# A change to a kernel

A Trainium2 kernel in raw Bass. Each change is traced through the code before it is run; then its result is given, and at the end why.

## The inputs

From the reference program:

~~~python
D_MODEL = 2048
BATCH = 1
SEQ = 256
DEPTH = 2
HEAD_DIM = 128
MLA_HEADS = 4
MLA_Q_LORA = 512
MLA_KV_LORA = 256
MLA_NOPE = 128
MLA_ROPE = 64
MLA_V = 128
FOX_HEADS = 4
NSA_HEADS = 8
NSA_KV_GROUPS = 2
NSA_GQA = NSA_HEADS // NSA_KV_GROUPS
NSA_CMP_LEN = 32
NSA_CMP_STRIDE = 16
NSA_CMP_HIDDEN = 512
NSA_SLC_BLOCK = 64
NSA_TOPK = 16
NSA_WINDOW = 512
NSA_SLC_Q_BLOCK = 64
W_MLA = MLA_HEADS * MLA_V
W_FOX = FOX_HEADS * HEAD_DIM
W_NSA = NSA_HEADS * HEAD_DIM
D_MIX = W_MLA + W_FOX + W_NSA
NSA_KV = NSA_KV_GROUPS * HEAD_DIM
IN_SPLITS = (MLA_Q_LORA, MLA_KV_LORA, MLA_ROPE,
             W_FOX, W_FOX, W_FOX, FOX_HEADS,
             W_NSA, NSA_KV, NSA_KV, NSA_KV, NSA_KV, NSA_KV, NSA_KV, 3 * NSA_HEADS)
IN_COLS = sum(IN_SPLITS)
Q_BLOCK = 128
ROPE_THETA = 500000.0
PARTIAL_ROT = HEAD_DIM // 4
D_FF = 4 * D_MODEL
MAX_POS_OFFSET = 1024
EPS = 1e-6
NEG = -1e30
BIG = 1e30
kernel_name = 'hybrid_mla_fox_nsa_block'
f32 = jnp.float32
~~~

The reference program's inputs, by name, type and shape:

~~~text
x: float32 [1, 256, 2048]
c: float32 [1, 2048]
positions: int32 [1, 256]
ada_w: float32 [2, 2048, 12288]
ada_b: float32 [2, 12288]
norm_mix: float32 [2, 2048]
norm_mlp: float32 [2, 2048]
w_in: float32 [2, 2048, 4956]
fox_b_f: float32 [2, 4]
mla_q_norm: float32 [2, 512]
mla_w_uq: float32 [2, 512, 768]
mla_kv_norm: float32 [2, 256]
mla_w_ukv: float32 [2, 256, 1024]
nsa_pos_k: float32 [2, 32, 128]
nsa_pos_v: float32 [2, 32, 128]
nsa_cmp_k_w1: float32 [2, 4096, 512]
nsa_cmp_k_w2: float32 [2, 512, 128]
nsa_cmp_v_w1: float32 [2, 4096, 512]
nsa_cmp_v_w2: float32 [2, 512, 128]
out_norm: float32 [2, 2048]
w_out: float32 [2, 2048, 2048]
mlp_w1: float32 [2, 2048, 8192]
mlp_w2: float32 [2, 8192, 2048]
final_norm: float32 [2048]
~~~

## The kernel

This version passes the check below. Parts that the changes do not touch are left out, as marked.

~~~python
import numpy as np
from contextlib import ExitStack
import concourse.bass as bass
from concourse import mybir
F32 = mybir.dt.float32
F32R = mybir.dt.float32r
I32 = mybir.dt.int32
ALU = mybir.AluOpType
ACT = mybir.ActivationFunctionType
AX = mybir.AxisListType
P = 128
D = 2048
SEQ = 256
LAYERS = 2
KT = D // P
FF = 4 * D
EPS = 1e-6
NEG = -1e30
MLA_SCALE = (128 + 64) ** -0.5
HEAD_SCALE = 128 ** -0.5
THETA = 500000.0
TWO_PI = 2 * np.pi
CHUNKS = {
# ... lines 24 to 31 left out
ORDER = []
# ... lines 33 to 42 left out
FRONT = len(ORDER)
assert FRONT == 158 and ORDER.count("cw1") == 32, FRONT
OUT_KT = [0, 2, 8, 10, 12, 14, 4, 6]
OUT_SPLIT = {0: "omla0", 2: "omla1", 4: "ofox0", 6: "ofox1", 8: "onsa0", 10: "onsa1", 12: "onsa2", 14: "onsa3"}
SUPERS = 4
MLP_LEN = SUPERS * 64
LAYER = FRONT + MLP_LEN
RING = 4
ALL = LAYERS * LAYER
def mlp_order():
    out = []
    for b in range(4):
        for ch in range(3):
            out += [(0, ch)] * 2
    out += [(0, ch) for ch in range(3, 8) for p in range(8)]
    return out + [(s, ch) for s in range(1, SUPERS) for ch in range(8) for p in range(8)]
PIECES = []
# ... lines 60 to 65 left out
def acc_of(chunk):
    return CHUNKS[chunk][3] if type(chunk) is str else (8 * chunk[0] + chunk[1]) % 3
LAST_PIECE, ACC_USE = {}, {}
# ... lines 69 to 74 left out
UNITS = [("mla", h) for h in range(4)] + [("slc", 7), ("win", 7)] + \
        [("slc", 0), ("slc", 1), ("slc", 2), ("win", 0), ("win", 1), ("win", 2)] + \
        [("slc", h) for h in range(3, 7)] + [("win", h) for h in range(3, 7)] + [("fox", h) for h in range(4)]
NU = len(UNITS)
UNIT_NO = {u: i for i, u in enumerate(UNITS)}
SLOTS = [0, 1, 2, 3, 4, 5, None, None] + list(range(6, 20)) + [None, None] + list(range(20, 24)) + [None, None]
SLOT_AT = [62, 65, 68, 71, 74, 77, 80, 83] + [95, 97, 99, 101, 103, 105, 109, 110, 112, 113, 114, 115, 117, 118] + \
          [120, 121] + [128, 129, 131, 133, 135, 137]
assert len(SLOTS) == len(SLOT_AT)
NQ_T = {0: "nqa0", 1: "nqa0", 2: "nqa1", 3: "nqb0", 4: "nqb0", 5: "nqb1", 6: "nqb1", 7: "nq7"}
PE_PRE, PE_POST, SIDE = {}, {}, {}
T_NO, T_BANK = {}, {}
ADA_BLOCKS = []
def side(Q, step, prio):
    SIDE.setdefault(Q, []).append((prio, len(SIDE[Q]), step))
def t_step(l, at, name, side_at, bank=0, prio=2, pre=False):
    (PE_PRE if pre else PE_POST).setdefault(at, []).append(("T", l, name))
    T_BANK[l, name] = bank
    side(side_at, ("T", l, name), prio)
def spread(n, first, last, skip=()):
    at = [q for q in range(first, last + 1) if q not in skip]
    return [at[(i * len(at)) // n] for i in range(n)]
def ada_block(l, kind, b, at):
    block = len(ADA_BLOCKS)
    ADA_BLOCKS.append((l, kind, b))
    for i, q in enumerate(at):
        if q is not None:
            side(q, ("ada", 16 * block + i), 5)
    return block
# ... lines 104 to 122 left out
for l in range(LAYERS):
    F = l * LAYER
    M = F + FRONT
# ... lines 126 to 158 left out
    side(F + 93, ("forget2", l), 3)
    side(F + 101, ("hpre", l, 1), 1)
    steps = [(24, "cq0"), (25, "cq1"), (26, "ckv0"), (27, "kr"), (30, "nq7"), (31, "kcT"), (36, "vcT"), (37, "ks"),
             (38, "uq0n"), (39, "uq0r"), (42, "uq1n"), (43, "uq1r"), (50, "k0"), (56, "kw"), (58, "k1"), (76, "hid0"),
             (81, "kcmp"), (91, "nqa0"), (92, "nqa1"), (96, "cum"), (102, "hid1"), (105, "nqb0"), (106, "nqb1"),
             (107, "vcmp"), (108, "vrep"), (112, "csc"), (113, "fq0"), (114, "fq1"), (115, "cpt"), (118, "co0"),
             (119, "co1"), (120, "co2"), (121, "co3"), (122, "omla0"), (123, "omla1"), (124, "fk0"), (125, "fk1"),
             (126, "onsa0"), (127, "onsa1"), (128, "onsa2"), (129, "onsa3"), (132, "gta0"), (133, "gta1"),
             (138, "gta2"), (139, "gta3"), (142, "ofox0"), (143, "ofox1")]
    for part in range(3):
        PE_POST.setdefault(F + 109 + part, []).append(("csc", l, part))
    def block_at(la, kind, b, first, last, name):
        at = spread(16, first, last, cw1_at)
        ada_block(la, kind, b, at)
        if name:
            steps.append((at[-1] - F, name))
    if l == 0:
        block_at(0, "M", 0, 22, 55, "adaM0")
        block_at(0, "G", 0, 57, 87, "adaG0")
        block_at(0, "G", 1, 90, 113, "adaG1")
        block_at(0, "M", 1, 115, 130, "adaM1")
        block_at(0, "M", 2, 132, 147, "adaM2")
    else:
        block_at(1, "G", 0, F + 4, F + 30, "adaG0")
        block_at(1, "G", 1, F + 40, F + 110, "adaG1")
        block_at(1, "H", 0, F + 118, F + 142, None)
        steps += [(146, "gtm0"), (147, "gtm1")]
    steps = [s for i, s in sorted(enumerate(steps), key=lambda e: (e[1][0], e[0]))]
    for q, name in steps:
        t_step(l, F + q, name, F + q + 3)
    for s, q in enumerate(SLOT_AT):
        PE_POST.setdefault(F + q, []).append(("slot", l, s))
        side(F + q + 3, ("slot", l, s), 3)
        side(F + q + 4, ("exp", l, s), 1)
    side(F + 86, ("rms", l, "omla"), 4)
    side(F + 125, ("rms", l, "onsa"), 4)
    side(F + 141, ("rms", l, "ofox"), 4)
    side(F + 40, ("cw2", l), 4)
    side(F + 143, ("bias", l), 4)
    for j in range(4):
# ... lines 199 to 214 left out
    mlp_steps = []
    for (s, j), at in u_t.items():
# ... lines 217 to 219 left out
    blocks = []
    if l == 0:
        blocks.append((0, "M", 3, -10, 10, "adaM3"))
        blocks.append((0, "H", 0, 12, 28, None))
        mlp_steps += [(29, "gtm0", 0), (30, "gtm1", 0)]
    blocks.append((l, "H", 1, 34 if l == 0 else 12, 53, None))
    mlp_steps += [(54, "gtm2", 0), (55, "gtm3", 1)]
    if l == 0:
        for i in range(8):
            kind, b = ("A", i) if i < 4 else ("M", i - 4)
            blocks.append((1, kind, b, 58 + 24 * i, 58 + 24 * i + 20, f"next{kind}{b}"))
    for la, kind, b, first, last, name in blocks:
        at = spread(16, M + first, M + last, range(M - 3, M + 3))
        ada_block(la, kind, b, at)
        if name:
            mlp_steps.append((at[-1] - M, name, 0))
    mlp_steps = [s for i, s in sorted(enumerate(mlp_steps), key=lambda e: (e[1][0], e[0]))]
    for q, name, bank in mlp_steps:
        t_step(l, M + q, name, M + q + 3, bank)
    for s in range(SUPERS):
        for j in range(4):
            q = M + 64 * s + 8 * (4 + j) + 10
            if s < SUPERS - 1 or j < 3:
                side(q, ("resid", l, (s, 4 + j), j), 3)
                if s == SUPERS - 1:
                    side(q + (2 if j < 2 else 1), ("square", l + 1, "n1", j), 4)
                    if l == LAYERS - 1:
                        side(q + 3, ("gain", j), 4)
border(ALL, LAYERS - 1, (SUPERS - 1, 7), LAYERS, "n1")
for Q in SIDE:
    SIDE[Q] = [step for prio, i, step in sorted(SIDE[Q], key=lambda e: e[:2])]
BORDERS = [FRONT, LAYER, LAYER + FRONT, ALL]
HALF_NO = {(0, "wo3"): 1, (0, (SUPERS - 1, 7)): 2, (1, "wo3"): 3, (1, (SUPERS - 1, 7)): 4}
PACKS = 2
T_COUNT = [PACKS, 0]
# ... lines 255 to 261 left out
SPLIT_KINDS = ("n1_", "n2_", "cq0", "cq1", "ckv0", "kcT", "vcT", "ofox", "omla", "onsa", "u0_", "u1_", "u2_", "u3_")
SPLIT_NO, X_NO, RESIDUALS = {}, {}, 0
# ... lines 264 to 277 left out
DVE_ORDER = [("ada", n) for n in range(16)] + DVE_ORDER
assert [n for k, n in DVE_ORDER if k == "ada"] == list(range(16 * len(ADA_BLOCKS))), "tiles out of order"
TILES = 16 * len(ADA_BLOCKS)
FIRST_RING = 8
FIRST_TILES = 64
BLOCK_NO = {b: i for i, b in enumerate(ADA_BLOCKS)}
def ada_of(l, name):
    if name[:4] == "next":
        return BLOCK_NO[1, name[4], int(name[5])]
    if name[:3] == "ada":
        return BLOCK_NO[l, name[3], int(name[4])]
    return BLOCK_NO[l, "H", int(name[3]) // 2]
COLUMNS_NO = {}
# ... lines 291 to 293 left out
ADA_LAST = {}
# ... lines 295 to 300 left out
DVE_AT = {e: i for i, e in enumerate(DVE_ORDER)}
LOADS = []
# ... lines 303 to 312 left out
Y_SLOT, Y_NO, Y_BEFORE = {}, {}, {}
# ... lines 314 to 327 left out
Y_LAST_T = {"cq": "cq1", "ckv": "kr", "kc": "kcT", "vc": "ks", "uq0": "uq0r", "uq1": "uq1r", "vs": "kw", "kv0": "k0",
            "kv1": "k1", "nqa": "nqa1", "nqb": "nqb1", "fq": "fq1", "fk": "fk1"}
Y_LAST_SPLIT = {"cq": "cq1", "ckv": "ckv0"}
# ... lines 331 to 335 left out
RMS = [(0, "n1", None)]
# ... lines 337 to 339 left out
GAINS = 54
G_MIX, G_MLP, G_OUT, G_Q, G_KV = 0, 16, 32, 48, 52
def trunk(nc, x, c, positions, inv_freq, ada_w, ada_b, norm_mix, norm_mlp, w_in, fox_b_f, mla_q_norm, mla_w_uq,
          mla_kv_norm, mla_w_ukv, nsa_pos_k, nsa_pos_v, cmp_k_w1, cmp_k_w2, cmp_v_w1, cmp_v_w2,
          out_norm, w_out, mlp_w1, mlp_w2, final_norm, out):
    with ExitStack() as ctx:
        def sb(name, shape, dt=F32):
            return ctx.enter_context(nc.sbuf_tensor(name, shape, dt))
        def sem(name):
            return ctx.enter_context(nc.semaphore(name))
        X = sb("X", [P, 2, D])
# ... lines 351 to 355 left out
        ada_acc = sb("ada_acc", [P, 1024])
        ybuf = sb("ybuf", [P, 2, 2, 512])
        arena = sb("arena", [P, 12544])
        ident, ones, tri, causal = sb("ident", [P, P]), sb("ones", [P, P]), sb("tri", [P, P]), sb("causal", [P, P])
        gcols = sb("gcols", [P, LAYERS * GAINS + KT])
        bcols = sb("bcols", [P, LAYERS, 96])
        posT = sb("posT", [P, LAYERS, 2, 32])
        ada_A, ada_M = sb("ada_A", [P, 2, 16]), sb("ada_M", [P, 2, 16])
        scale_A, scale_M, gate_cols = sb("scale_A", [P, KT]), sb("scale_M", [P, KT]), sb("gate_cols", [P, KT])
# ... lines 365 to 372 left out
        Rsel = sb("Rsel", [32, P])
        I2 = sb("I2", [64, 32])
        bmask = sb("bmask", [P, 8])
        small = sb("small", [P, 176])
        ss, ms, rstd, mhalf = small[:, 0:2], small[:, 2:4], small[:, 4:6], small[:, 6:8]
        pos_f = small[:, 8:10]
        nmax = small[:, 16:24].rearrange("p (u b) -> p u b", u=4)
        psums = small[:, 24:32].rearrange("p (u b) -> p u b", u=4)
        fac = small[:, 32:34]
        lf = small[:, 40:48].rearrange("p (m h) -> p m h", m=2)
        lfa = small[:, 48:56].rearrange("p (m h) -> p m h", m=2)
        lfb = small[:, 56:64].rearrange("p (m h) -> p m h", m=2)
        gates = small[:, 64:112].rearrange("p (m h r) -> p m h r", m=2, h=8)
        cmx, csum = small[:, 112:128], small[:, 128:144]
        ss4 = small[:, 144:152].rearrange("p (m j) -> p m j", m=2)
        SS = {name: small[:, 152 + 2 * i:154 + 2 * i] for i, name in enumerate(("cq", "ckv", "omla", "onsa", "ofox"))}
        def area(at, n):
            return arena[:, at:at + n]
        MQ, O_MLA = area(0, 1024).rearrange("p (h t) -> p h t", h=4), area(0, 1024).rearrange("p (h m n) -> p h m n", h=4, m=2)
        MQR, MKR = area(1024, 512).rearrange("p (a t) -> p a t", a=2), area(1536, 256)
        junk_mla = area(1024, 512).rearrange("p (h n) -> p h n", h=4)
        cs, cpt = area(1024, 256), area(1280, 256).rearrange("p (m q) -> p m q", m=2)
        vcmp = arena[0:32, 1536:1664]
        MK = area(1792, 1024).rearrange("p (h t) -> p h t", h=4)
        hpre, hid = arena[0:64, 1792:2304], area(2304, 128).rearrange("p (j r) -> p j r", j=4)
        hx, ht, kcmp = area(2432, 128), area(2560, 128), area(2688, 32)
        FK = area(1792, 1024).rearrange("p (h t) -> p h t", h=4)
        MV = area(2816, 1024).rearrange("p (m n) -> p m n", m=2)
        VBD = area(2816, 1024).rearrange("p (h n) -> p h n", h=8)
        FV = area(2816, 1024).rearrange("p (m n) -> p m n", m=2)
        GTM = area(1792, 2048)
        KS, KW = (area(3840 + 512 * i, 512).rearrange("p (g t) -> p g t", g=2) for i in range(2))
        VS, VW = (area(4864 + 512 * i, 512).rearrange("p (m n) -> p m n", m=2) for i in range(2))
        junk_o = [area(3840, 1024), area(4864, 1024)]
        NQ = area(5888, 2048).rearrange("p (h t) -> p h t", h=8)
        GTA, FNB = area(5888, 2048), area(5888, 2048)
        blk = area(7936, 1024).rearrange("p (l r) -> p l r", l=32)
        ONSA = area(7936, 2048).rearrange("p (h m n) -> p h m n", h=8, m=2)
        ONSA_T = area(7936, 2048).rearrange("p (h t) -> p h t", h=8)
# ... lines 412 to 414 left out
        FQ, O_FOX = area(11520, 1024).rearrange("p (h t) -> p h t", h=4), area(11520, 1024).rearrange("p (h m n) -> p h m n", h=4, m=2)
        first_raw = area(0, FIRST_RING * 1024).rearrange("p (r n) -> p r n", r=FIRST_RING)
        uflat = [uT_hi[:, :, :].rearrange("p k t -> p (k t)"), uT_lo[:, :, :].rearrange("p k t -> p (k t)")]
        BLK = [u[:, 1536:1536 + 33 * 64] for u in uflat]
        rows = ybuf[:, :, :, :].rearrange("p b m n -> p (b m) n")[:, :, 0:P]
        c_rows = ybuf[0:KT, 0, 0, P:2 * P]
        pair = ctx.enter_context(nc.psum_tensor("pair", [P, 2, 512], F32))
        acc = [ctx.enter_context(nc.psum_tensor(f"acc{i}", [P, 2, 512], F32)) for i in range(2)] + [pair]
        bank_S = pair[:, 0, :].rearrange("p (a t) -> p a t", a=4)
        bank_PT = pair[:, 1, :].rearrange("p (a t) -> p a t", a=4)
        bank_T = ctx.enter_context(nc.psum_tensor("bank_T", [P, 2, SEQ], F32))
        bank_O = ctx.enter_context(nc.psum_tensor("bank_O", [P, 2, SEQ], F32))
        BANKS = [bank_T, bank_O]
        FLAT = [b[:, :, :].rearrange("p a t -> p (a t)") for b in BANKS]
# ... lines 429 to 435 left out
        t_full, t_free = [sem("t_full"), sem("o_full")], [sem("t_free"), sem("o_free")]
# ... lines 437 to 456 left out
        def t_no(l, name):
            return T_NO[l, name]
        def t_is_free(l, name):
            return t_free[T_BANK[l, name]], T_NO[l, name] + 1
        def t_is_full(l, name):
            return t_full[T_BANK[l, name]], T_NO[l, name] + 1
        def chunk_done(l, chunk):
            return LAST_PIECE[l, chunk] + 1
        def acc_out(l, chunk):
            return acc_free[acc_of(chunk)], ACC_USE[l, chunk] + 1
        def split_value(l, name):
            return SPLIT_NO[l, name] + 1
        def y_value(l, name):
            return y_full[Y_SLOT[l, name]], Y_NO[l, name] + 1
        def y_slot(l, name):
            return ybuf[:, Y_SLOT[l, name]]
        def y_half(l, name, t):
            return ybuf[:, Y_SLOT[l, name], :, 256 * t:256 * t + 256]
        def rms_no(l, name, m=None):
            return RMS.index((l, name, m))
        def sums_no(l, name):
            return 10 * l + 2 * ("cq", "ckv", "omla", "onsa", "ofox").index(name) + 2
        def quarter(l, name):
            m = "ab".index(name[3])
            return ybuf[:, Y_SLOT[l, f"{name[:2]}y0{name[3]}"], m, :].rearrange("p (k t) -> p k t", k=4)
        def gains(l, at, n):
            return gcols[:, l * GAINS + at:l * GAINS + at + n]
        def unit(l, u):
            return l * NU + u + 1
        def free_y(eng, l, name):
            before = Y_BEFORE[l, name]
            if before is not None and before[0] == l and before[1] in Y_LAST_T:
                eng.wait_ge(*t_is_full(l, Y_LAST_T[before[1]]))
                if before[1] in Y_LAST_SPLIT:
                    eng.wait_ge(split_done, split_value(l, Y_LAST_SPLIT[before[1]]))
# ... lines 492 to 547 left out
            def link(ins):
                nonlocal n
                n += 1
                ins.then_inc(pool_own, 1)
                pool.wait_ge(pool_own, n)
            def select(out_, fill, base, pattern, mult, op=ALU.is_ge):
                link(gp.affine_select(out=out_, in_=out_, compare_op=op, fill=fill, base=base, pattern=pattern,
                                      channel_multiplier=mult))
# ... lines 556 to 589 left out
        def _(act):
# ... lines 591 to 604 left out
            def hi(Q, n):
                act.wait_ge(raw_landed[Q % RING], 16 * (Q // RING + 1))
                if Q >= RING:
                    act.wait_ge(piece_used, Q - RING + 1)
                a.activation(w_hi[:, Q % RING, :, 0:n], w_raw[:, Q % RING, :, 0:n], ACT.Copy).then_inc(hi_done, 1)
            def x_squares(k, j, halves=(0, 1)):
                if k:
                    act.wait_ge(x_squared, 8 * k + 2 * j + halves[0])
                for m in halves:
                    a.activation(junk[m], X[:, m, 512 * j:512 * j + 512], ACT.Square, accum_out=ss4[:, m, j:j + 1]
                                 ).then_inc(x_squared, 1)
            def squares(l, name, srcs, junks):
                for m in range(2):
                    if junks[0] is junks[1] and m:
                        act.wait_ge(sumsq, sums_no(l, name) - 1)
                    a.activation(junks[m], srcs[m], ACT.Square, accum_out=SS[name][:, m:m + 1]).then_inc(sumsq, 1)
            def split_hi(l, name, v, dst, scales, shifts=None):
                bank, free = T_BANK[l, name], t_free[T_BANK[l, name]]
                act.wait_ge(*t_is_full(l, name))
                for k in range(2):
                    if shifts is None:
                        ins = a.activation(v[:, k, :], BANKS[bank][:, k, :], ACT.Copy, scale=scales[:, k:k + 1])
                    else:
                        ins = a.activation(v[:, k, :], BANKS[bank][:, k, :], ACT.Identity, scale=scales[:, k:k + 1],
                                           bias=shifts[:, k:k + 1])
                ins.then_inc(free, 1)
                act.wait_ge(*t_is_free(l, name))
                a.activation(dst, v, ACT.Copy).then_inc(v_hi, 1)
# ... lines 633 to 645 left out
            def turn_out(l, name, dst, n, scale=1.0):
                act.wait_ge(*t_is_full(l, name))
                a.activation(dst, FLAT[0][:, 0:n], ACT.Copy, scale=scale).then_inc(t_free[0], 1)
            def flat(ap):
                return ap.rearrange("p a t -> p (a t)")
# ... lines 651 to 723 left out
            def relu(l, s, j):
                act.wait_ge(piece_used, chunk_done(l, (s, j)))
                if j == 0 and s:
                    act.wait_ge(x_done, X_NO[l, (s - 1, 7)])
                if j >= 2:
                    act.wait_ge(split_done, split_value(l, f"u{s}_{2 * j - 3}"))
                a.activation(y_slot(l, (s, j)), acc[acc_of((s, j))][:, :, :], ACT.Relu
                             ).then_inc(y_full[Y_SLOT[l, (s, j)]], 1)
                act.wait_ge(*y_value(l, (s, j)))
                act.sem_inc(acc_free[acc_of((s, j))], 1)
            def slot(l, s):
                b = SLOTS[s - 1] if s >= 1 else None
                if b is not None:
                    act.wait_ge(s_pt, unit(l, b))
                    a.activation(PTb[:, b % 2, :], bank_PT[:, 0:3, :].rearrange("p a t -> p (a t)"), ACT.Copy
                                 ).then_inc(s_ptev, 1)
            def exps(l, s):
                u = SLOTS[s]
                if u is not None:
                    act.wait_ge(s_max, unit(l, u))
                    a.activation(Pb[:, u % 2, 0:128], bank_S[:, 0, :], ACT.Exp, bias=nmax[:, u % 4, 0:1],
                                 accum_out=psums[:, u % 4, 0:1])
                    a.activation(Pb[:, u % 2, 128:384], bank_S[:, 1:3, :].rearrange("p a t -> p (a t)"), ACT.Exp,
                                 bias=nmax[:, u % 4, 1:2], accum_out=psums[:, u % 4, 1:2]).then_inc(s_exp, 1)
# ... lines 748 to 794 left out
            def rms(l, name):
                last = {"omla": ("mla", 3), "onsa": ("win", 6), "ofox": ("fox", 3)}[name]
                act.wait_ge(s_oev, unit(l, UNIT_NO[last]))
                if name == "onsa":
                    act.wait_ge(*t_is_free(l, "co3"))
                    srcs = [ONSA[:, :, m, :] for m in range(2)]
                    junks = [j.rearrange("p (h n) -> p h n", h=8) for j in junk_o]
# ... lines 802 to 809 left out
            def hidden(l, j):
                act.wait_ge(piece_used, cw1_done(l, j))
                if j:
                    act.wait_ge(*t_is_full(l, "hid0"))
                    a.activation(hpre, acc[1][0:64, 1, :], ACT.Copy).then_inc(acc_free[1], 1)
                else:
                    a.activation(hpre, acc[1][0:64, 0, :], ACT.Copy).then_inc(hpre_done, 1)
            def cw1_done(l, j):
                at = [Q for Q in range(l * LAYER, l * LAYER + FRONT) if PIECES[Q][1] == "cw1"]
                return at[16 * j + 15] + 1
            def bias_rows(l):
                act.wait_ge(s_pv, unit(l, UNIT_NO["fox", 3]))
                act.dma_start(GTM, ada_b[l:l + 1, 5 * D:6 * D].broadcast_to([P, D])).then_inc(bias_landed, 16)
            def fill_first(j):
                free_y(act, 0, f"n1y{j}")
                act.wait_ge(rstd_done, rms_no(0, "n1") + 1)
                y = y_slot(0, f"n1y{j}")
                for m in range(2):
                    ins = a.activation(y[:, m, :], X[:, m, 512 * j:512 * j + 512], ACT.Copy, scale=rstd[:, m:m + 1])
                ins.then_inc(y_full[Y_SLOT[0, f"n1y{j}"]], 1)
            def result(m):
                act.wait_ge(rstd_done, rms_no(LAYERS, "n1", m) + 1)
                act.wait_ge(gain_done, 2)
                for j in range(2):
                    xs = X[:, m, 512 * j:512 * j + 512]
                    a.activation(xs, xs, ACT.Copy, scale=rstd[:, m:m + 1]).then_inc(out_act, 1)
            def after(Q):
                for step in SIDE.get(Q, []):
# ... lines 838 to 849 left out
                    elif kind == "forget":
                        act.wait_ge(fz, l + 1)
                        a.activation(lfb, lfb, ACT.Exp, scale=-1.0).then_inc(fe, 1)
                        act.wait_ge(fe, 2 * l + 1)
                        a.activation(lfb, lfb, ACT.Ln, bias=1.0).then_inc(fe, 1)
                    elif kind == "rms":
                        rms(l, step[2])
# ... lines 857 to 903 left out
        def _(dve):
# ... lines 905 to 907 left out
            def link(ins):
                nonlocal own
                own += 1
                ins.then_inc(dve_own, 1)
                dve.wait_ge(dve_own, own)
            def bc(ap, axis, n):
                ap = ap.unsqueeze(axis)
                shape = list(ap.shape)
                shape[axis] = n
                return ap.broadcast_to(shape)
            dve.wait_ge(t_full[0], 1)
            v.tensor_copy(gcols[:, LAYERS * GAINS:], FLAT[0][:, 0:KT]).then_inc(t_free[0], 1)
            dve.wait_ge(silu_e, 1)
            link(v.tensor_scalar_add(silu_c[:], silu_c[:], 1.0))
            link(v.reciprocal(silu_c[:], silu_c[:]))
            link(v.tensor_tensor(silu_c[:], silu_c[:], gcols[:, LAYERS * GAINS:], ALU.mult))
            def columns():
                dve.wait_ge(t_full[0], 2)
                n = LAYERS * GAINS
                v.tensor_copy(gcols[:, 0:n], FLAT[0][:, 0:n])
                v.tensor_copy(bcols[:, :, :].rearrange("p l c -> p (l c)"), FLAT[0][:, n:n + 192])
                v.tensor_copy(posT[:].rearrange("p l k s -> p (l k s)"), FLAT[0][:, n + 192:n + 192 + P]
                              ).then_inc(t_free[0], 1)
            def angles():
                dve.wait_ge(loaded, 48)
# ... lines 933 to 939 left out
                MAGIC = 1.5 * 2 ** 23
# ... lines 941 to 959 left out
            def ada_tile(n):
# ... lines 961 to 963 left out
                    dve.wait_ge(first_landed[n % FIRST_RING], 16 * (n // FIRST_RING + 1))
                else:
                    raw = ada_raw[:, n % 2, :]
                    dve.wait_ge(ada_landed[n % 2], 16 * ((n - FIRST_TILES) // 2 + 1))
                if kt == 0:
                    if n:
                        dve.wait_ge(ada_used, n)
                        dve.wait_ge(*t_is_full(*ADA_LAST[n // KT - 1]))
                    ins = v.tensor_scalar(ada_acc[:], raw, silu_c[:, 0:1], None, ALU.mult)
                else:
                    dve.wait_ge(ada_used, n)
                    ins = v.scalar_tensor_tensor(ada_acc[:], raw, silu_c[:, kt:kt + 1], ada_acc[:], ALU.mult, ALU.add)
                ins.then_inc(ada_used, 1)
            def ada_columns(l, name):
                la, kind, b = ADA_BLOCKS[ada_of(l, name)]
                if kind == "G":
                    dve.wait_ge(*t_is_full(l, name))
                    v.tensor_tensor(gate_cols[:, 8 * b:8 * b + 8], FLAT[0][:, 0:8],
                                    bcols[:, l, 32 + 8 * b:40 + 8 * b], ALU.add).then_inc(t_free[0], 1)
                    return
                cols, mul, at, first = (ada_A, scale_A, G_MIX, 0) if kind == "A" else (ada_M, scale_M, G_MLP, 48)
                bias = bcols[:, la, first:first + 32].rearrange("p (s k) -> p s k", s=2)[:, :, 4 * b:4 * b + 4]
                dve.wait_ge(*t_is_full(l, name))
                v.tensor_tensor(cols[:, :, 4 * b:4 * b + 4], FLAT[0][:, 0:8].rearrange("p (s k) -> p s k", s=2), bias,
                                ALU.add).then_inc(t_free[0], 1)
                dve.wait_ge(*t_is_free(l, name))
                v.scalar_tensor_tensor(mul[:, 4 * b:4 * b + 4], cols[:, 1, 4 * b:4 * b + 4], 1.0,
                                       gains(la, at + 4 * b, 4), ALU.add, ALU.mult).then_inc(columns_done, 1)
            def mean_square(l, name, width, sums):
                v.tensor_scalar(ms, sums, 1.0 / width, EPS, ALU.mult, ALU.add).then_inc(meansq, 1)
                dve.wait_ge(rstd_done, rms_no(l, name) + 1)
            def norm(l, name, m=None):
                k = 2 * l + (name == "n2")
                dve.wait_ge(x_squared, 8 * k + (7 if m == 0 else 8))
                cols = slice(0, 2) if m is None else slice(m, m + 1)
                link(v.tensor_reduce(ss[:, cols], ss4[:, cols, :], AX.X, ALU.add))
                v.tensor_scalar(ms[:, cols], ss[:, cols], 1.0 / D, EPS, ALU.mult, ALU.add).then_inc(meansq, 1)
                if k:
                    dve.wait_ge(rstd_done, rms_no(l, name, m) + 1)
            def gain(j):
                dve.wait_ge(x_squared, 16 * LAYERS + 2 * j + 2)
                if j == 0:
                    dve.wait_ge(fn_landed, 16)
                xs = X[:, :, 512 * j:512 * j + 512]
                v.tensor_tensor(xs, xs, bc(FNB[:, 512 * j:512 * j + 512], 1, 2), ALU.mult).then_inc(gain_done, 1)
            def result(m):
                dve.wait_ge(gain_done, 3)
                xs = X[:, m, 1024:1536]
                v.tensor_scalar(xs, xs, rstd[:, m:m + 1], None, ALU.mult).then_inc(out_dve, 1)
                xs = X[:, m, 1536:2048]
                v.scalar_tensor_tensor(xs, xs, rstd[:, m:m + 1], FNB[:, 1536:2048], ALU.mult, ALU.mult
                                       ).then_inc(out_dve, 1)
            def fill(l, which, j, half=None):
                name = f"{which}y{j}" + ("" if half is None else "ab"[half])
                free_y(dve, l, name)
                y = y_slot(l, name)
                for m in range(2) if half is None else (half,):
                    ins = v.tensor_scalar(y[:, m, :], X[:, m, 512 * j:512 * j + 512], rstd[:, m:m + 1], None, ALU.mult)
                ins.then_inc(y_full[Y_SLOT[l, name]], 1)
            def lo(Q, n):
                dve.wait_ge(hi_done, Q + 1)
                v.tensor_tensor(w_lo[:, Q % RING, :, 0:n], w_raw[:, Q % RING, :, 0:n],
                                w_hi[:, Q % RING, :, 0:n].bitcast(F32), ALU.subtract).then_inc(lo_done, 1)
            def rope(x1, x2, cs_, sn_, ta, tb):
                v.tensor_tensor(ta, x1, sn_, ALU.mult)
                v.tensor_tensor(tb, x2, sn_, ALU.mult)
                v.tensor_tensor(x1, x1, cs_, ALU.mult)
                link(v.tensor_tensor(x2, x2, cs_, ALU.mult))
                v.tensor_tensor(x1, x1, tb, ALU.subtract)
                return v.tensor_tensor(x2, x2, ta, ALU.add)
            def rope_heads(y, col, heads):
                hv = y[:, :, col:col + 128 * heads].rearrange("p m (h d) -> p m h d", h=heads)
                n = 2 * heads * 16
                ta = rope_a[:, 0:n].rearrange("p (m h f) -> p m h f", m=2, h=heads)
                tb = rope_b[:, 0:n].rearrange("p (m h f) -> p m h f", m=2, h=heads)
                cs_, sn_ = bc(cos[:, :, 0:32:2], 2, heads), bc(sin[:, :, 0:32:2], 2, heads)
                return rope(hv[:, :, :, 0:16], hv[:, :, :, 16:32], cs_, sn_, ta, tb)
            def scaled(l, name, width):
                y = y_slot(l, name)
                dve.wait_ge(sumsq, sums_no(l, name))
                mean_square(l, name, width, SS[name])
                for m in range(2):
                    last = v.tensor_scalar(y[:, m, 0:width], y[:, m, 0:width], rstd[:, m:m + 1], None, ALU.mult)
                return last
            def evac(l, name):
# ... lines 1049 to 1088 left out
                if name == "nqa":
                    v.tensor_copy(y[:, :, 0:384], a_[:, :, 4:388])
                    v.tensor_tensor(lfa, a_[:, :, 0:4], bc(fbias[:, l, :], 1, 2), ALU.add).then_inc(done, 1)
                    dve.wait_ge(*acc_out(l, name))
                    v.tensor_scalar(lf, lfa, -1.0, None, ALU.mult)
# ... lines 1094 to 1101 left out
            def residual(l, chunk, j, m=None):
# ... lines 1103 to 1105 left out
                if chunk == "wo0":
                    dve.wait_ge(*t_is_full(l, "fk1"))
                n = X_NO[(l, chunk) if m is None else (l, chunk, m)]
                if n > 1:
                    dve.wait_ge(x_done, n - 1)
                dve.wait_ge(*t_is_free(l, name))
                if m == 0:
                    dve.wait_ge(half_done, HALF_NO[l, chunk])
# ... lines 1114 to 1123 left out
                else:
                    ins.then_inc(free, 1)
                    dve.wait_ge(*acc_out(l, chunk))
                v.tensor_tensor(xs, xs, tmp, ALU.add).then_inc(x_done, 1)
            def split(l, name, v_, dst_lo, hi_src):
                dve.wait_ge(v_hi, split_value(l, name))
                v.tensor_tensor(dst_lo, v_, hi_src.bitcast(F32), ALU.subtract).then_inc(split_done, 1)
            def t_out(l, name):
# ... lines 1132 to 1136 left out
                elif name in ("kcT", "vcT"):
                    j = ("kcT", "vcT").index(name)
                    dve.wait_ge(*t_is_full(l, name))
                    if j:
                        dve.wait_ge(split_done, split_value(l, "kcT"))
                    b4 = blk.rearrange("p s (g n) -> p s g n", g=2)
                    v.memset(b4[:, :, :, 15:16], 0.0)
                    for half in range(2):
                        src = bank_T[:, :, 16 * half:16 * half + 240].rearrange("p g (n s) -> p s g n", s=16)
                        pe_ = posT[:, l, j, 16 * half:16 * half + 16]
                        for gi in range(2):
                            ins = v.tensor_tensor(b4[:, 16 * half:16 * half + 16, gi, 0:15], src[:, :, gi, :],
                                                  bc(pe_, 2, 15), ALU.add)
                    ins.then_inc(t_free[0], 1)
                    dve.wait_ge(v_hi, split_value(l, name))
                    B = BLK[j][:, 0:2048].rearrange("p (s r) -> p s r", s=32)
# ... lines 1153 to 1168 left out
                elif name[:3] == "gtm":
                    j = int(name[3])
                    gate = GTM[:, 512 * j:512 * j + 512]
                    dve.wait_ge(*t_is_full(l, name))
                    dve.wait_ge(bias_landed, 16 * l + 16)
                    v.tensor_tensor(gate, gate, FLAT[T_BANK[l, name]], ALU.add).then_inc(t_free[T_BANK[l, name]], 1)
# ... lines 1175 to 1194 left out
                elif name == "vrep":
                    dve.wait_ge(*t_is_full(l, name))
                    v.tensor_tensor(VBD, bc(FLAT[0][:, 0:128], 1, 8), bc(bmask[:], 2, 128), ALU.mult
                                    ).then_inc(t_free[0], 1)
                elif name == "csc":
                    dve.wait_ge(*t_is_full(l, name))
                    c4 = cs.rearrange("p (m h n) -> p m h n", m=2, h=8)
                    c3 = cs.rearrange("p (r n) -> p r n", n=16)
                    v.tensor_tensor(c4, FLAT[0][:, 0:256].rearrange("p (m h n) -> p m h n", m=2, h=8),
                                    bc(cmask[:], 2, 8), ALU.add).then_inc(t_free[0], 1)
                    dve.wait_ge(*t_is_free(l, name))
                    link(v.tensor_reduce(cmx, c3, AX.X, ALU.max))
                    v.tensor_tensor(c3, c3, bc(cmx, 2, 16), ALU.subtract).then_inc(cmp_x, 1)
# ... lines 1208 to 1214 left out
                elif name[:2] == "co":
                    j = int(name[2:])
                    m, half = j // 2, j % 2
                    dve.wait_ge(s_oev, heads_out)
                    dve.wait_ge(*t_is_full(l, name))
                    o = ONSA[:, 4 * half:4 * half + 4, m, :]
                    v.tensor_tensor(o, o, FLAT[0].rearrange("p (h n) -> p h n", h=4), ALU.add).then_inc(t_free[0], 1)
                elif name[0] == "u" and name[2] == "_":
                    s, t = int(name[1]), int(name[3:])
# ... lines 1224 to 1226 left out
            def diagonals(l, j):
                if j == 0:
                    dve.wait_ge(*t_is_full(l, "fq1"))
                if j >= 2:
                    dve.wait_ge(*t_is_full(l, f"gta{j - 2}"))
                for k in range(4):
                    ins = v.tensor_scalar(ybuf[:, 1, j % 2, 128 * k:128 * k + 128], ident[:],
                                          gate_cols[:, 4 * j + k:4 * j + k + 1], None, ALU.mult)
                ins.then_inc(diag_done, 1)
            def norm_o(l, name):
                o, width = {"ofox": (O_FOX, 512), "omla": (O_MLA, 512), "onsa": (ONSA, 1024)}[name]
                dve.wait_ge(sumsq, sums_no(l, name))
                mean_square(l, name, width, SS[name])
                for m in range(2):
                    ins = v.tensor_scalar(o[:, :, m, :], o[:, :, m, :], rstd[:, m:m + 1], None, ALU.mult)
                ins.then_inc(o_ready, 1)
# ... lines 1243 to 1316 left out
        def _(pe):
            pe.wait_ge(consts, 1)
            pe.wait_ge(c_landed, 16)
            pe.transpose(FLAT[0][:, 0:KT], c_rows, ident[0:KT, 0:KT]).then_inc(t_full[0], 1)
            pe.wait_ge(packed, 16 * 8 * LAYERS)
            pe.wait_ge(t_free[0], 1)
            o = 0
            for n, count in enumerate((LAYERS * GAINS, 96, 96, P)):
                mm = pe.transpose(FLAT[0][:, o:o + count], rows[0:count, n, :], ident[0:count, 0:count])
                o += count
            mm.then_inc(t_full[0], 1)
            pe.wait_ge(consts, 3)
            def t_begin(l, name):
                bank, n = T_BANK[l, name], T_NO[l, name]
                if n:
                    pe.wait_ge(t_free[bank], n)
                return BANKS[bank], FLAT[bank], t_full[bank]
            def turn(l, name, blocks, ready):
                bank, flat_, full = t_begin(l, name)
                pe.wait_ge(*ready)
                for k, halves in enumerate(blocks):
                    for m in range(2):
                        mm = pe.transpose(bank[:, k, P * m:P * m + P], halves[m], ident[:])
                mm.then_inc(full, 1)
            def from_y(l, name, cols):
                y = y_slot(l, name)
                return [[y[:, m, c0:c0 + P] for m in range(2)] for c0 in cols]
            Y_SOURCE = {"nqa0": ("nqa", (0, 128)), "nqa1": ("nqa", (256,)), "fq0": ("fq", (0, 128)),
# ... lines 1345 to 1351 left out
            def t_in(l, name):
                if name[:3] in ("n1_", "n2_") and name[3] in "ab":
# ... lines 1354 to 1356 left out
                    for k in range(4):
                        mm = pe.transpose(flat_[:, P * k:P * k + P], y_slot(l, yn)[:, m, P * k:P * k + P], ident[:])
                    mm.then_inc(full, 1)
                elif name[:3] in ("n1_", "n2_"):
                    k = int(name[3:])
# ... lines 1362 to 1364 left out
                    yn, cols = Y_SOURCE[name]
                    turn(l, name, from_y(l, yn, cols), y_value(l, yn))
                elif name[0] == "u" and name[2] == "_":
                    s, t = int(name[1]), int(name[3:])
                    yn = (s, t // 2)
                    turn(l, name, from_y(l, yn, [256 * (t % 2), 256 * (t % 2) + 128]), y_value(l, yn))
                elif name[:4] in ("ofox", "omla", "onsa"):
                    j = int(name[-1])
                    i = ("omla", "onsa", "ofox").index(name[:4])
                    o = (O_MLA, ONSA, O_FOX)[i]
                    turn(l, name, [[o[:, h, m, :] for m in range(2)] for h in (2 * j, 2 * j + 1)], (o_ready, l * 3 + i + 1))
                else:
                    bank, flat_, full = t_begin(l, name)
                    if name[:3] in ("ada", "nex"):
                        pe.wait_ge(ada_used, KT * ada_of(l, name) + KT)
                        for k in range(8):
                            mm = pe.matmul(flat_[:, k:k + 1], ada_acc[:, P * k:P * k + P], ones[:, 0:1], start=True, stop=True)
                    elif name[:3] == "gta":
                        j = int(name[3])
                        pe.wait_ge(diag_done, 4 * l + j + 1)
                        mm = pe.matmul(flat_, ones[:], ybuf[:, 1, j % 2, :], start=True, stop=True)
                    elif name[:3] == "gtm":
                        half = int(name[3]) % 2
                        pe.wait_ge(ada_used, KT * ada_of(l, name) + KT)
                        mm = pe.matmul(flat_, ones[:], ada_acc[:, 512 * half:512 * half + 512], start=True, stop=True)
                    elif name == "cum":
                        pe.wait_ge(fl, l + 1)
                        pe.matmul(bank[0:4, 0, 0:128], lf[:, 0, :], tri[:], start=True, stop=True)
                        pe.matmul(bank[0:4, 0, 128:256], lf[:, 0, :], ones[:], start=True, stop=False)
                        mm = pe.matmul(bank[0:4, 0, 128:256], lf[:, 1, :], tri[:], start=False, stop=True)
                    elif name in ("hid0", "hid1"):
# ... lines 1396 to 1416 left out
                    else:
                        m, half = int(name[2:]) // 2, int(name[2:]) % 2
                        mm = pe.matmul(flat_, cpt[:, m, :], VBD[:, 4 * half:4 * half + 4, :].rearrange("p h n -> p (h n)"),
                                       start=True, stop=True)
                    mm.then_inc(full, 1)
            def compressed_scores(l, part):
                bank, flat_, full = t_begin(l, "csc") if part == 0 else (bank_T, FLAT[0], t_full[0])
                if part == 0:
                    pe.wait_ge(t_free[0], t_no(l, "nqb1") + 1)
                for h in ((0, 1, 2), (3, 4, 5), (6, 7))[part]:
                    for m in range(2):
                        o = 128 * m + 16 * h
                        mm = pe.matmul(flat_[:, o:o + 16], NQ[:, h, P * m:P * m + P],
                                       kcmp[:, 16 * (h // 4):16 * (h // 4) + 16], start=True, stop=True)
                if part == 2:
                    mm.then_inc(full, 1)
            def product(Q, halves=(0, 1)):
                l, chunk, p = PIECES[Q]
# ... lines 1435 to 1438 left out
                if type(chunk) is not str:
                    s, ch = chunk
                    if ch == 0 and s == 0:
                        pe.wait_ge(split_done, split_value(l, f"n2_{p}" if p > 1 else f"n2_{'ab'[halves[0]]}"))
                    if ch >= 4:
                        st_hi, st_lo = uT_hi, uT_lo
                        if ch == 4:
                            pe.wait_ge(split_done, split_value(l, f"u{s}_{p}"))
                else:
                    w, c0, n, x_ = CHUNKS[chunk]
                    if chunk == "cq":
                        pe.wait_ge(split_done, split_value(l, f"n1_{p}" if p > 1 or l == 0 else f"n1_{'ab'[halves[0]]}"))
                    elif w == "uq":
                        st_hi, st_lo, last = uT_hi, uT_lo, p == 1
# ... lines 1453 to 1469 left out
                if 1 in halves:
                    mm.then_inc(piece_used, 1)
                elif Q + 1 in BORDERS:
                    mm.then_inc(half_done, 1)
            def compress(Q):
                l, chunk, p = PIECES[Q]
# ... lines 1476 to 1481 left out
                for k in range(2):
# ... lines 1483 to 1485 left out
                    mm = pe.matmul(acc[1][:, j, :], st, w_lo[:, Q % RING, k, :], start=False, stop=kt == 31)
                mm.then_inc(piece_used, 1)
            def scores(l, u):
                kind, h = UNITS[u]
# ... lines 1490 to 1493 left out
                parts = {"mla": (f"uq{h // 2}r", f"k{h // 2}"), "fox": (f"fq{h // 2}", f"fk{h // 2}", "cum"),
                         "slc": (NQ_T[h], "ks"), "win": (NQ_T[h], "kw")}[kind]
                pe.wait_ge(t_free[0], max(t_no(l, t) for t in parts) + 1)
                for m in range(2):
                    qt = slice(P * m, P * m + P)
# ... lines 1499 to 1509 left out
                    else:
                        k_ = KS if kind == "slc" else KW
                        mm = pe.matmul(o, NQ[:, h, qt], k_[:, h // 4, 0:keys], start=True, stop=True)
                mm.then_inc(s_scores, 1)
            def probs_t(l, u):
                pe.wait_ge(s_exp, unit(l, u))
                if u:
                    pe.wait_ge(s_ptev, unit(l, u - 1))
                for k in range(3):
                    mm = pe.transpose(bank_PT[:, k, :], Pb[:, u % 2, P * k:P * k + P], ident[:])
                mm.then_inc(s_pt, 1)
            def values(l, u):
                kind, h = UNITS[u]
                pe.wait_ge(s_ptev, unit(l, u))
                if u:
                    pe.wait_ge(s_oev, unit(l, u - 1))
                pe.wait_ge(*acc_out(l, {"slc": "vs", "win": "vw", "fox": "fv", "mla": f"kv{h // 2}"}[kind]))
                V, c0 = {"fox": (FV, P * h), "mla": (MV, P * h), "slc": (VS, P * (h // 4)), "win": (VW, P * (h // 4))}[kind]
                v0, v1 = V[:, 0, c0:c0 + P], V[:, 1, c0:c0 + P]
                pt = PTb[:, u % 2, :]
                pe.matmul(bank_O[:, 0, 0:P], pt[:, 0:P], v0, start=True, stop=True)
                pe.matmul(bank_O[:, 1, 0:P], pt[:, P:2 * P], v0, start=True, stop=False)
                pe.matmul(bank_O[:, 1, 0:P], pt[:, 2 * P:3 * P], v1, start=False, stop=True).then_inc(s_pv, 1)
            def slot(l, s):
                if s >= 2 and SLOTS[s - 2] is not None:
                    values(l, SLOTS[s - 2])
                if SLOTS[s] is not None:
                    scores(l, SLOTS[s])
                if s >= 1 and SLOTS[s - 1] is not None:
                    probs_t(l, SLOTS[s - 1])
            def then(Q):
                for kind, l, what in PE_POST.get(Q, []):
                    if kind == "csc":
                        compressed_scores(l, what)
                    elif kind == "T" and what != "csc":
                        t_in(l, what)
                    elif kind == "slot":
                        slot(l, what)
# ... lines 1548 to 1567 left out
_INS = ["x", "c", "positions", "inv_freq", "ada_w", "ada_b", "norm_mix", "norm_mlp", "w_in", "fox_b_f", "mla_q_norm",
        "mla_w_uq", "mla_kv_norm", "mla_w_ukv", "nsa_pos_k", "nsa_pos_v", "nsa_cmp_k_w1", "nsa_cmp_k_w2",
        "nsa_cmp_v_w1", "nsa_cmp_v_w2", "out_norm", "w_out", "mlp_w1", "mlp_w2", "final_norm"]
def kernel(**inputs):
# ... lines 1572 to 1576 left out
    for name in _INS:
        a = freq if name == "inv_freq" else np.ascontiguousarray(inputs[name])
        arrays[f"in_{name}"] = a
        args.append(nc.dram_tensor(f"in_{name}", a.shape, mybir.dt.from_np(a.dtype), kind="ExternalInput").ap())
    args.append(nc.dram_tensor("result", (1, SEQ, D), F32, kind="ExternalOutput").ap())
# ... lines 1582 to 1585 left out
~~~

## The check

Each version is built for the chip and then run in the instruction-level simulator with its race detector on. The run must end, and the outputs must be finite and agree with the reference within bounds. A version can fail by a data race, a semaphore race, a deadlock, NaN or inf, wrong values, a read of memory that it has not written, or a refusal by the build. The simulator fills memory that was never written with NaN and refuses most reads of bytes that still belong to an earlier tile.

## Change 1, to the kernel above

~~~diff
--- before.py
+++ after.py
@@ -171,7 +171,11 @@
         at = spread(16, first, last, cw1_at)
         ada_block(la, kind, b, at)
         if name:
-            steps.append((at[-1] - F, name))
+            if name in ("adaM1", "adaM2"):
+                steps.append((at[-1] - F, name))
+            else:
+                steps.append((at[-1] - F, name + "a"))
+                steps.append((at[-1] - F + 1, name + "b"))
     if l == 0:
         block_at(0, "M", 0, 22, 55, "adaM0")
         block_at(0, "G", 0, 57, 87, "adaG0")
@@ -180,7 +184,7 @@
         block_at(0, "M", 2, 132, 147, "adaM2")
     else:
         block_at(1, "G", 0, F + 4, F + 30, "adaG0")
-        block_at(1, "G", 1, F + 40, F + 110, "adaG1")
+        block_at(1, "G", 1, F + 40, F + 105, "adaG1")
         block_at(1, "H", 0, F + 118, F + 142, None)
         steps += [(146, "gtm0"), (147, "gtm1")]
     steps = [s for i, s in sorted(enumerate(steps), key=lambda e: (e[1][0], e[0]))]
@@ -232,7 +236,11 @@
         at = spread(16, M + first, M + last, range(M - 3, M + 3))
         ada_block(la, kind, b, at)
         if name:
-            mlp_steps.append((at[-1] - M, name, 0))
+            if name == "adaM3":
+                mlp_steps.append((at[-1] - M, name, 0))
+            else:
+                mlp_steps.append((at[-1] - M, name + "a", 0))
+                mlp_steps.append((at[-1] - M + 1, name + "b", 0))
     mlp_steps = [s for i, s in sorted(enumerate(mlp_steps), key=lambda e: (e[1][0], e[0]))]
     for q, name, bank in mlp_steps:
         t_step(l, M + q, name, M + q + 3, bank)
@@ -385,6 +393,7 @@
         gates = small[:, 64:112].rearrange("p (m h r) -> p m h r", m=2, h=8)
         cmx, csum = small[:, 112:128], small[:, 128:144]
         ss4 = small[:, 144:152].rearrange("p (m j) -> p m j", m=2)
+        asum = small[:, 164:172]
         SS = {name: small[:, 152 + 2 * i:154 + 2 * i] for i, name in enumerate(("cq", "ckv", "omla", "onsa", "ofox"))}
         def area(at, n):
             return arena[:, at:at + n]
@@ -976,17 +985,28 @@
                 ins.then_inc(ada_used, 1)
             def ada_columns(l, name):
                 la, kind, b = ADA_BLOCKS[ada_of(l, name)]
+                sums = FLAT[0][:, 0:8]
+                if name[-1] in "ab":
+                    half = "ab".index(name[-1])
+                    dve.wait_ge(*t_is_full(l, name))
+                    v.tensor_reduce(asum[:, 4 * half:4 * half + 4], FLAT[0].rearrange("p (k t) -> p k t", k=4), AX.X,
+                                    ALU.add).then_inc(t_free[0], 1)
+                    if half == 0:
+                        return
+                    dve.wait_ge(*t_is_free(l, name))
+                    sums = asum
                 if kind == "G":
-                    dve.wait_ge(*t_is_full(l, name))
-                    v.tensor_tensor(gate_cols[:, 8 * b:8 * b + 8], FLAT[0][:, 0:8],
-                                    bcols[:, l, 32 + 8 * b:40 + 8 * b], ALU.add).then_inc(t_free[0], 1)
+                    v.tensor_tensor(gate_cols[:, 8 * b:8 * b + 8], sums, bcols[:, l, 32 + 8 * b:40 + 8 * b], ALU.add)
                     return
                 cols, mul, at, first = (ada_A, scale_A, G_MIX, 0) if kind == "A" else (ada_M, scale_M, G_MLP, 48)
                 bias = bcols[:, la, first:first + 32].rearrange("p (s k) -> p s k", s=2)[:, :, 4 * b:4 * b + 4]
-                dve.wait_ge(*t_is_full(l, name))
-                v.tensor_tensor(cols[:, :, 4 * b:4 * b + 4], FLAT[0][:, 0:8].rearrange("p (s k) -> p s k", s=2), bias,
-                                ALU.add).then_inc(t_free[0], 1)
-                dve.wait_ge(*t_is_free(l, name))
+                add = (cols[:, :, 4 * b:4 * b + 4], sums.rearrange("p (s k) -> p s k", s=2), bias, ALU.add)
+                if name[-1] == "b":
+                    link(v.tensor_tensor(*add))
+                else:
+                    dve.wait_ge(*t_is_full(l, name))
+                    v.tensor_tensor(*add).then_inc(t_free[0], 1)
+                    dve.wait_ge(*t_is_free(l, name))
                 v.scalar_tensor_tensor(mul[:, 4 * b:4 * b + 4], cols[:, 1, 4 * b:4 * b + 4], 1.0,
                                        gains(la, at + 4 * b, 4), ALU.add, ALU.mult).then_inc(columns_done, 1)
             def mean_square(l, name, width, sums):
@@ -1377,7 +1397,11 @@
                     bank, flat_, full = t_begin(l, name)
                     if name[:3] in ("ada", "nex"):
                         pe.wait_ge(ada_used, KT * ada_of(l, name) + KT)
-                        for k in range(8):
+                        if name[-1] in "ab":
+                            c0 = 512 * "ab".index(name[-1])
+                            for k in range(4):
+                                mm = pe.transpose(flat_[:, P * k:P * k + P], ada_acc[:, c0 + P * k:c0 + P * k + P], ident[:])
+                        for k in () if name[-1] in "ab" else range(8):
                             mm = pe.matmul(flat_[:, k:k + 1], ada_acc[:, P * k:P * k + P], ones[:, 0:1], start=True, stop=True)
                     elif name[:3] == "gta":
                         j = int(name[3])
~~~

### Trace

1. The hunks in order.
 - `block_at`: the front's named blocks, except adaM1 and adaM2, become two T steps, `a` at `at[-1]` and `b` one Q later.
 - Layer 1's G1 block ends at F+105 instead of F+110.
 - MLP blocks: the same split for the `next…` names; adaM3 stays whole.
 - `asum = small[:, 164:172]` is new.
 - `ada_columns`: halves are reduced from `FLAT[0]` (bank_T) into `asum`, with t_free[0] raised by the reduce; the G add loses its increment, and the A/M add of a half goes through `link`.
 - `t_in`: a half does four transposes of `ada_acc` into bank_T instead of eight one-column matmuls.

2. Memory of `asum`. `SS` has five entries, `152 + 2 * i`, so columns 152 to 161; `ss4` is 144 to 151. `small` is 176 wide. Columns 164 to 171 overlap no printed view. Closed.

3. Arithmetic. For half b, k=0, the PE transposes `ada_acc[:, 512:640]` into `flat_[:, 0:128]`. Output partition p holds column 512+p over the 128 source partitions. Reducing over t gives that column's sum, which the matmul by `ones[:, 0:1]` gave before. Half a fills `asum` 0..3 and half b 4..7, so `(s k)` with s=2, k=4 is the old order. Four 128-column fp32 outputs make 2 KiB, exactly one bank. Nothing accumulates, so several start flags in one bank do no harm; the Trainium skill (PSUM page) says so of four packed transposes. PE writes PSUM and VectorE reads one PSUM input: legal.

4. Names. `ada_of` reads `name[3]`, `name[4]` or `name[5]`: "adaG0b" gives G, 0 and "nextM3b" gives M, 3. Unsplit names end in a digit, so `name[-1] in "ab"` is false for them. All G names here are split, so the G path without a t_full wait of its own is always reached after the half's wait. The dispatch in `t_out`, `COLUMNS_NO` and the fill of `ADA_LAST` are left out. `columns_done` still rises once per A or M block, on half b only, so block numbering stays valid.

5. Is `asum` read before it is written? Half a's reduce raises t_free[0]. Half b's reduce waits t_full, raises t_free, and `dve.wait_ge(*t_is_free(l, name))` precedes the add. That value, T_NO+1 of half b, lies above half a's, so both reduces are complete. Closed by that wait. For A/M, `link` waits on dve_own before `cols[:, 1, …]` is read. The next block's reduce overwrites `asum` only after other waits downstream of the add, an ordinary in-order write after read.

6. Is `gate_cols` unordered now? The add carries no increment, and t_free no longer covers it, so `diagonals`' wait on fq1 alone does not prove it done. The skill's VectorE page warns that a following op may read a scalar operand stale. What stands between? In layer 0, adaG1b's output is at about Q 116. From 115 the M1 tiles run, each raising `ada_used`, and the following one waits `ada_used, n`. DVE is a FIFO queue, so a tile after the add completing implies the add completed. `diagonals` feed gta0 at 132, whose own issue position is left out. In layer 1 the G1 add is near 107, and csc's `link(v.tensor_reduce(cmx…))` at 115 waits DVE's own completion. The chain lo, product, piece_used, hi and `hi_done` also returns to DVE every few pieces. Closed by these waits on the printed lines.

7. Could `ada_acc` be overwritten between the halves? The next block's tile 0 has `dve.wait_ge(*t_is_full(*ADA_LAST[n // KT - 1]))`. gtm0 and gtm1 already share a block, so the map must hold the last reader; its fill is left out. PE's t_full for half b follows its four transposes.

8. Does that wait deadlock? Half b needs half a's t_free, which DVE gives at `at[-1]+3`, priority 2, before tiles at priority 5.
 - M0 (22..55), without skips: index (15*34)//16=31, so a=53, b=54. Half a is freed at 56; the next tile is at 57 or later. Open.
 - G0 (57..87): a=86, freed at 89; the next tile is at 90 or later.
 - nextA0: M+58..78, index 19, a=77, b=78, freed at 80; the next block starts at 82.
 - The tight one is layer 0's G1 (90..113) before M1 at 115. For 17 to 32 usable places the last pick is next to last: 112. Half a is output at 115 at priority 2, the tile at 115 at priority 5. DVE passes half a before blocking.

9. Between the halves lies fq0 at 113, listed before adaG1b, so adaG1b waits for fq0's t_free, whose output is at side 116. If DVE evacuated fq0, its tile at 115 would block first. If ACT does, through the scaled copy that `turn_out` offers, ACT reaches 116: `hi(116)` needs piece_used 113, and exp of the slot at 112 needs s_max, which DVE gives at 115 priority 3, before the tile. PE has lo up to there, runs fq0 after adaG1a is freed, then adaG1b. Which engine takes fq0 is left out, as is the number of cw1 places skipped in 90..113; eight skips would move the pick to 113. The second cw1 half must finish before `hpre` at 101, so 112 and 113 are clear of it. No printed line shows a cycle.

10. Layer 1 G1 and csc. With 110 kept, half b could fall on 109, behind csc part 0 in `PE_POST`, and its `t_begin` waits for csc's t_free, which needs part 2 at 111: a cycle. Ending at 105 bounds half b at 106, before 109. Correct as changed. adaM1 kept whole is consistent too: its half a would be output at 133 against M2's tile at 132.

11. Weighing. No data race, bad operand or wrong sum was found. The riskiest access is the unsignalled `gate_cols` add, closed by the following tiles' `dve.wait_ge(ada_used, n)`; the remaining doubt is step 9's slot order around 112 to 116. The forecast is that the version runs to the end and agrees with the reference.

Verdict before the run: it passes the check (chance of passing: 73 in 100).

### Result

The version passed the check. It also gave the right result on a Trainium2 chip.

## Why change 1 passed

A near version deadlocked:

~~~text
DeadlockException: Deadlock detected!
simulate(): machine quiescent with 21 timeline(s) still parked — deadlock:
  core 0 I-13240: parked on SemWait { wait: SyncWait { sync_type: semaphore, id: 128, ant_name: Some("t_free"), wait_mode: sem_ge_imm, wait_value: Some(58), wait_reg: None }, receive_overhead_ns: 12 }
  core 0 I-2552: parked on SemWait { wait: SyncWait { sync_type: semaphore, id: 137, ant_name: Some("meansq"), wait_mode: sem_ge_imm, wait_value: Some(6), wait_reg: None }, receive_overhead_ns: 35 }
[cut]
~~~

From that version to this one:

~~~diff
--- before.py
+++ after.py
@@ -172,6 +172,9 @@
         ada_block(la, kind, b, at)
         if name:
-            steps.append((at[-1] - F, name + "a"))
-            steps.append((at[-1] - F + 1, name + "b"))
+            if name in ("adaM1", "adaM2"):
+                steps.append((at[-1] - F, name))
+            else:
+                steps.append((at[-1] - F, name + "a"))
+                steps.append((at[-1] - F + 1, name + "b"))
     if l == 0:
         block_at(0, "M", 0, 22, 55, "adaM0")
@@ -182,5 +185,5 @@
     else:
         block_at(1, "G", 0, F + 4, F + 30, "adaG0")
-        block_at(1, "G", 1, F + 40, F + 110, "adaG1")
+        block_at(1, "G", 1, F + 40, F + 105, "adaG1")
         block_at(1, "H", 0, F + 118, F + 142, None)
         steps += [(146, "gtm0"), (147, "gtm1")]
@@ -234,6 +237,9 @@
         ada_block(la, kind, b, at)
         if name:
-            mlp_steps.append((at[-1] - M, name + "a", 0))
-            mlp_steps.append((at[-1] - M + 1, name + "b", 0))
+            if name == "adaM3":
+                mlp_steps.append((at[-1] - M, name, 0))
+            else:
+                mlp_steps.append((at[-1] - M, name + "a", 0))
+                mlp_steps.append((at[-1] - M + 1, name + "b", 0))
     mlp_steps = [s for i, s in sorted(enumerate(mlp_steps), key=lambda e: (e[1][0], e[0]))]
     for q, name, bank in mlp_steps:
~~~

The tight place is the join between two ada blocks. DVE's first tile of a block runs `dve.wait_ge(*t_is_full(*ADA_LAST[n // KT - 1]))`, so it needs the previous block's half `b`. PE issues `b` only after `t_begin` sees half `a` freed, and DVE frees `a` three Q after it is issued. So `a`'s output must precede the next block's first tile in DVE order. This rule comes from the code.

In the near version adaM1 was split: `spread(16, 115, 130)` ends at 130, so `a` is output at 133, while adaM2's first tile stands at 132. DVE waits for `b`, PE waits for `a`. PE's `t_free` wait 58 fits adaM1b: 2 packs, 41 listed steps, 6 earlier halves and adaM1a, plus eight steps if the left-out lines hold those. The `meansq` waiter is likely only downstream.

Keeping `("adaM1", "adaM2")` and adaM3 whole removes the half that DVE must free. Split, adaM2 (output 150, next tile 148) and adaM3 (M+13 against M+12) would close the same cycle; not run alone. Ending layer 1's G1 at 105 also keeps half `b` ahead of csc part 0 at 109; with 110 kept, whether half `b` lands on 109 depends on the left-out `cw1_at`, and a hang there was not run alone either.

The trace in hindsight. Steps 8 to 10 decided it; step 10 names the near version's cycle exactly, "output at 133 against M2's tile at 132". Step 4 is false in "on half b only": the whole adaM1, adaM2 and adaM3 also reach the `scalar_tensor_tensor` that raises `columns_done`, with no half b; its once per A or M block is right. Steps 4, 6, 7 and 9 leaned on left-out lines. The pass settles step 9's doubts: neither fq0's output nor the cw1 skips in 90..113 closed a cycle, so G1's half a was freed before the tile at 115. Step 10 covered adaM1 but did not work out adaM2 or adaM3.

To carry over. When one hand-over through a bank becomes two, check that the consumer's output of the first half comes, in its own queue, before any step of its that waits for the second half; recount the schedule at every block join.
